# A change to a kernel

A Trainium2 kernel in Tile for eight cores. Each change is traced through the code before it is run; then its result is given, and at the end why.

## The inputs

From the reference program:

~~~python
D_MODEL = 2048
BATCH = 1
SEQ = 256
DEPTH = 2
N_META = 16
BLOCK = 128
FRONT_PAD = (-N_META) % BLOCK
N_A_LAYERS = DEPTH // 2
N_B_LAYERS = DEPTH - N_A_LAYERS
RWKV_HEAD = 64
RWKV_HEADS = D_MODEL // RWKV_HEAD
LORA_DECAY = 96
LORA_ICLR = 96
LORA_VRES = 64
LORA_GATE = 256
SB_HEAD = 128
SB_HEADS = D_MODEL // SB_HEAD
D_FF = -(-8 * D_MODEL // (3 * 256)) * 256
RMS_EPS = 1e-6
GN_EPS = 64e-5
kernel_name = 'hybrid_rwkv7_stickbreaking_yoco'
~~~

The reference program's inputs, by name, type and shape, before any split over the cores:

~~~text
x: bfloat16 [1, 256, 2048]
meta_tokens: bfloat16 [16, 2048]
mix_norm_g: bfloat16 [2, 2048]
ffn_norm_g: bfloat16 [2, 2048]
ffn_w_gate: bfloat16 [2, 2048, 5632]
ffn_w_up: bfloat16 [2, 2048, 5632]
ffn_w_down: bfloat16 [2, 5632, 2048]
rwkv_mu: bfloat16 [1, 6, 2048]
rwkv_w_r: bfloat16 [1, 2048, 2048]
rwkv_w_k: bfloat16 [1, 2048, 2048]
rwkv_w_v: bfloat16 [1, 2048, 2048]
rwkv_w_o: bfloat16 [1, 2048, 2048]
rwkv_dec_w0: bfloat16 [1, 2048]
rwkv_dec_w1: bfloat16 [1, 2048, 96]
rwkv_dec_w2: bfloat16 [1, 96, 2048]
rwkv_a_w0: bfloat16 [1, 2048]
rwkv_a_w1: bfloat16 [1, 2048, 96]
rwkv_a_w2: bfloat16 [1, 96, 2048]
rwkv_g_w1: bfloat16 [1, 2048, 256]
rwkv_g_w2: bfloat16 [1, 256, 2048]
rwkv_k_k: bfloat16 [1, 2048]
rwkv_k_a: bfloat16 [1, 2048]
rwkv_r_k: bfloat16 [1, 32, 64]
rwkv_gn_w: bfloat16 [1, 2048]
rwkv_gn_b: bfloat16 [1, 2048]
rwkv_v_w0: bfloat16 [0, 2048]
rwkv_v_w1: bfloat16 [0, 2048, 64]
rwkv_v_w2: bfloat16 [0, 64, 2048]
kv_norm_g: bfloat16 [2048]
sb_w_k: bfloat16 [2048, 2048]
sb_w_v: bfloat16 [2048, 2048]
sb_k_gain: bfloat16 [128]
sb_w_q: bfloat16 [1, 2048, 2048]
sb_q_gain: bfloat16 [1, 128]
sb_w_o: bfloat16 [1, 2048, 2048]
~~~

## The kernel

This version passes the check below. Parts that the changes do not touch are left out, as marked.

~~~python
import concourse.tile as tile
from concourse import mybir
import concourse.kernels.custom_comms.mesh as mesh
F = mybir.dt.float32
R = mybir.dt.float32r
H = mybir.dt.float16
B = mybir.dt.bfloat16
I32 = mybir.dt.int32
OP = mybir.AluOpType
ACT = mybir.ActivationFunctionType
AXX = mybir.AxisListType.X
AX = ("core_a", "core_b", "hbm")
GROUP = [list(range(8))]
D = 2048
EPS = 1e-6
GN_EPS = 64e-5
E05 = 0.6065306597126334
NMU = 6
(V_MIX, V_FFN, V_W0, V_A0, V_KK, V_KA, V_GNW, V_GNB, V_KVG, V_RK, V_QK) = (6, 8, 10, 11, 12, 13, 14, 15, 16, 17, 18)
NV = 19
def input_shard_spec():
    return {
# ... lines 23 to 53 left out
class Piece:
    def __init__(self, name, t0, n, C, blks):
        self.name, self.t0, self.n, self.C, self.blks = name, t0, n, C, blks
        self.m = n // 8
        self.levels = 6 if C > 64 else 5
def kernel(tc: tile.TileContext, ins: dict, outs: list) -> None:
    nc = tc.nc
    from contextlib import ExitStack
    with ExitStack() as es:
        K(tc, ins, outs, es).run()
def St(lat=None, wait=(), post=None, plat=0, acq=(), rel=(), **cost):
    return {"lat": lat, "wait": wait, "post": post, "plat": plat, "acq": acq, "rel": rel, "cost": cost}
class Weave:
    def __init__(self):
        self.free, self.ev, self.th, self.now = {}, {}, [], 0
        self.bias = {"a": 0, "b": 1500, "": 0}
        self.left = {"ag": 4, "gu": 1, "tm": 1, "scan": 2, "dsrc": 1, "attn": 1}
    def spawn(self, gen, t=None, bias=""):
        th = [gen, self.now if t is None else t, None, bias]
        self.th.append(th)
        self.fetch(th)
    def fetch(self, th):
        try:
            th[2] = next(th[0])
        except StopIteration:
            self.th.remove(th)
    def ready(self, th):
        t = th[1]
        if any(self.left[a] <= 0 for a in th[2]["acq"]):
            return None
        for w in th[2]["wait"]:
            if w not in self.ev:
                return None
            t = max(t, self.ev[w])
        return t
    def run(self):
        while self.th:
# ... lines 91 to 97 left out
            d = th[2]
            s = max([s] + [self.free.get(r, 0) for r in d["cost"] if r != "net"])
            for r, c in d["cost"].items():
                self.free[r] = max(s, self.free.get(r, 0)) + c
            if d["post"]:
                base = self.free["net"] - d["cost"]["net"] if "net" in d["cost"] else s
                self.ev[d["post"]] = base + d["plat"]
            other = [c for r, c in d["cost"].items() if r != "net"]
            self.now = th[1] = s + (d["lat"] if d["lat"] is not None else max(other + [0]))
            for a in d["acq"]:
                self.left[a] -= 1
            self.fetch(th)
            for a in d["rel"]:
                self.left[a] += 1
class K:
    def __init__(self, tc, ins, outs, es):
        self.tc, self.nc, self.ins, self.outs = tc, tc.nc, ins, outs
        self.cp = es.enter_context(tc.sbuf_pool(name="const", bufs=1))
        self.wp = es.enter_context(tc.sbuf_pool(name="wts", bufs=1))
        self.ap = es.enter_context(tc.sbuf_pool(name="act", bufs=1))
        self.pp = es.enter_context(tc.psum_pool(name="ps", bufs=1))
        self.uid = 0
        self.ns = 0
        self.wd = []
        self.A = Piece("a", 0, 144, 72, [(0, 16), (16, 128)])
        self.Bp = Piece("b", 144, 128, 64, [(144, 128)])
    def ps(self, tag="mm", dt=F, bufs=None):
        self.uid += 1
        bufs = bufs or {"mm": 2, "tr": 2}[tag]
        return self.pp.tile([128, 512 if dt in (F, R) else 1024], dt, name=f"ps{self.uid}", tag=tag, bufs=bufs)
    def mm(self, p):
        return self.ps2()[:, 0, :] if p.t0 else self.ps()
    def ps2(self, dt=F):
        self.uid += 1
        return self.pp.tile([128, 2, 512], dt, name=f"ps{self.uid}", tag="sc", bufs=2)
    def sb(self, shape, dt, tag, bufs=1):
        self.uid += 1
        return self.ap.tile(shape, dt, name=f"{tag}_{self.uid}", tag=tag, bufs=bufs)
    def ct(self, shape, dt, name):
        return self.cp.tile(shape, dt, name=name)
    def stream(self):
        self.ns += 1
        return f"s{self.ns % 4}"
    def ag(self, out, in_, pattern="R p f -> S p R f"):
        mesh.tile_mesh_allgather_device(self.tc, out, in_, pattern, replica_groups=GROUP, stream=self.stream())
    def a2a(self, out, in_):
        mesh.tile_mesh_alltoall_device(self.tc, out, in_, replica_groups=GROUP, stream=self.stream())
    def after(self, a, b):
        self.tc.add_manual_dep(a, b.name, mybir.DependencyInfo(mybir.DependencyClass.Sync, mybir.DependencyReason.DATA), reason="paced")
    def wdma(self, out, in_):
        i = self.nc.sync.dma_start(out=out, in_=in_).ins
        if self.gate is not None:
            self.after(i, self.gate)
            self.gate = None
        if len(self.wd) >= 3:
            self.after(i, self.wd[-3])
        self.wd.append(i)
        return i
    def rsqrt(self, out, x, P, m):
        self.nc.gpsimd.tensor_tensor(out, x, self.mhalf[0:P, 0:m], op=OP.pow)
    def consts(self):
# ... lines 159 to 165 left out
        nc.vector.tensor_copy(self.idr[:], idf[:])
        self.idb = self.ct([128, 128], B, "idb")
        nc.vector.tensor_copy(self.idb[:], idf[:])
        self.ones = self.ct([128, 272], F, "onesf")
        nc.vector.memset(self.ones[:], 1.0)
# ... lines 171 to 187 left out
    def masks(self):
        nc, g = self.nc, self.nc.gpsimd
        self.amask = {}
        for p, q0, nk in ((self.A, 16, 144), (self.Bp, 144, 272)):
            mk = self.ct([128, nk], F, "amask" + p.name)
            nc.vector.memset(mk[:], 0.0)
            g.affine_select(mk[:], mk[:], pattern=[[-1, nk]], compare_op=OP.is_gt, fill=-1e30, base=q0, channel_multiplier=1)
            self.amask[p.name] = mk
    def loads_first(self):
        nc, ins = self.nc, self.ins
        self.xrow = self.sb([128, 3, 256], B, "actv", 2)
        nc.sync.dma_start(out=self.xrow[:, 1, :], in_=ins["x"][0, 0:128, :])
        nc.sync.dma_start(out=self.xrow[:, 2, :], in_=ins["x"][0, 128:256, :])
        nc.scalar.dma_start(out=self.xrow[0:16, 0, :], in_=ins["meta_tokens"][:, :])
        va = self.sb([8, 256], B, "W0", 2)
        vr = self.sb([NV - 8, 256], B, "W1", 2)
        q = nc.scalar
        q.dma_start(out=va[V_MIX : V_MIX + 2, :], in_=ins["mix_norm_g"][:, :])
        q.dma_start(out=va[0:NMU, :], in_=ins["rwkv_mu"][0, :, :])
        q.dma_start(out=vr[V_W0 - 8 : V_W0 + 1 - 8, :], in_=ins["rwkv_dec_w0"][:, :])
        q.dma_start(out=vr[V_A0 - 8 : V_A0 + 1 - 8, :], in_=ins["rwkv_a_w0"][:, :])
        q.dma_start(out=vr[V_KK - 8 : V_KK + 1 - 8, :], in_=ins["rwkv_k_k"][:, :])
        q.dma_start(out=vr[V_KA - 8 : V_KA + 1 - 8, :], in_=ins["rwkv_k_a"][:, :])
        q = nc.sync
        q.dma_start(out=vr[V_FFN - 8 : V_FFN + 2 - 8, :], in_=ins["ffn_norm_g"][:, :])
        q.dma_start(out=vr[V_GNW - 8 : V_GNW + 1 - 8, :], in_=ins["rwkv_gn_w"][:, :])
        q.dma_start(out=vr[V_GNB - 8 : V_GNB + 1 - 8, :], in_=ins["rwkv_gn_b"][:, :])
        q.dma_start(out=vr[V_KVG - 8 : V_KVG + 1 - 8, :], in_=ins["kv_norm_g"].rearrange("(o c) -> o c", o=1))
        q.dma_start(out=vr[V_RK - 8 : V_RK + 1 - 8, :], in_=ins["rwkv_r_k"].rearrange("o h k -> o (h k)"))
        q.dma_start(out=vr[V_QK - 8 : V_QK + 1 - 8, 0:128], in_=ins["sb_k_gain"].rearrange("(o c) -> o c", o=1))
        q.dma_start(out=vr[V_QK - 8 : V_QK + 1 - 8, 128:256], in_=ins["sb_q_gain"][:, :])
        self.vrows = (va, vr)
    def loads_weights(self):
        nc, ins = self.nc, self.ins
        q = nc.sync
        self.gate = None
        def col(name, src, tag):
            t = self.wp.tile([128, 16, 256], B, name=name, tag=tag)
            for k in range(4):
                self.wdma(t[:, 4 * k : 4 * k + 4, :], src[k * 512 : k * 512 + 512, :].rearrange("(k p) n -> p k n", p=128))
            return t
        self.col = col
        w1b = self.wp.tile([128, 2, 96], B, name="dw1b")
        q.dma_start(out=w1b[:], in_=ins["rwkv_dec_w1"][0].rearrange("(j p) n -> p j n", p=128))
        self.dw1 = self.wp.tile([128, 2, 96], R, name="dw1")
        nc.scalar.copy(self.dw1[:], w1b[:])
        self.aw1 = self.wp.tile([128, 2, 96], B, name="aw1")
        q.dma_start(out=self.aw1[:], in_=ins["rwkv_a_w1"][0].rearrange("(j p) n -> p j n", p=128))
        self.gw1 = self.wp.tile([128, 2, 256], B, name="gw1")
        q.dma_start(out=self.gw1[:], in_=ins["rwkv_g_w1"][0].rearrange("(j p) n -> p j n", p=128))
        self.w_r = col("w_r", ins["rwkv_w_r"][0], "c0")
        self.w_k = col("w_k", ins["rwkv_w_k"][0], "c1")
        self.w_v = col("w_v", ins["rwkv_w_v"][0], "c2")
        self.dw2 = self.wp.tile([96, 256], B, name="dw2")
        q.dma_start(out=self.dw2[:], in_=ins["rwkv_dec_w2"][0])
        self.aw2 = self.wp.tile([96, 256], B, name="aw2")
        q.dma_start(out=self.aw2[:], in_=ins["rwkv_a_w2"][0])
        self.gw2 = self.wp.tile([128, 2, 256], B, name="gw2")
        q.dma_start(out=self.gw2[:], in_=ins["rwkv_g_w2"][0].rearrange("(j p) n -> p j n", p=128))
        self.w_o = col("w_o", ins["rwkv_w_o"][0], "c3")
        self.ffw = {}
    def loads_rest(self):
        ins = self.ins
        yield St(wait=["pra"])
        self.gate = self.tma
        self.load_ffn(0)
        col = self.col
        self.sk = col("sk", ins["sb_w_k"], "c0")
        self.sv = col("sv", ins["sb_w_v"], "c1")
        self.sq = col("sq", ins["sb_w_q"][0], "c2")
        yield St(wait=["Sb"], post="dn0", plat=17000)
        self.load_down(0)
        self.so = col("so", ins["sb_w_o"][0], "c3")
        self.load_ffn(1)
        self.load_down(1)
    def load_ffn(self, L):
        nc, ins = self.nc, self.ins
        gu = {"gate": [], "up": []}
        for fp, w in ((0, 256), (1, 256), (2, 192)):
            for nm in ("gate", "up"):
                t = self.wp.tile([128, 16, w], B, name=f"{nm}{L}{fp}", tag=f"{nm}{fp}", bufs=1)
                for q in range(4):
                    r0 = q * 512
                    self.wdma(t[:, q * 4 : q * 4 + 4, :], ins["ffn_w_" + nm][L][r0 : r0 + 512, fp * 256 : fp * 256 + w].rearrange("(k p) n -> p k n", p=128))
                gu[nm].append(t)
        self.ffw[L] = [gu, None, []]
    def load_down(self, L):
        dn = self.ffw[L][2]
        for k in range(6):
            dn.append(self.wp.tile([128, 2048], B, name=f"dn{L}{k}", tag=f"dn{k}", bufs=1))
            pr, r0 = (slice(64, 128), 640) if k == 5 else (slice(0, 128), k * 128)
            for c in range(1 if k == 5 else 2):
                w = 2048 if k == 5 else 1024
                self.wdma(dn[k][pr, c * w : c * w + w], self.ins["ffn_w_down"][L][r0 : r0 + pr.stop - pr.start, c * w : c * w + w])
    def half(self, L):
        if self.ffw[L][1] is None:
            gu = self.ffw[L][0]
            half = self.wp.tile([128, 16, 2, 64], B, name=f"guh{L}", tag="guh", bufs=1)
            for i, nm in enumerate(("gate", "up")):
                self.nc.vector.tensor_copy(half[:, :, i, :], gu[nm][2][:, :, 128:192])
            self.ffw[L][1] = half
        return self.ffw[L][1]
    def vec_prep(self):
        nc = self.nc
        self.vec = self.ct([128, 2, NV], F, "vec")
        for i, r0 in enumerate((0, 8)):
            vr = self.vrows[i]
            nv = vr.shape[0]
            p = self.ps("tr", B)
            pv = p[:, 0 : 2 * 32].rearrange("p (j v) -> p j v", j=2)
            for j in range(2):
                nc.tensor.transpose(pv[:, j, 0:nv], vr[:, j * 128 : (j + 1) * 128], self.idb[0:nv, 0:nv])
            nc.scalar.copy(self.vec[:, :, r0 : r0 + nv], pv[:, :, 0:nv])
        v = self.vec
        d = self.ct([128, 2, 4], F, "dvec")
        nc.vector.tensor_scalar(d[:, :, 0:2], v[:, :, V_W0 : V_W0 + 2], 0.5, None, op0=OP.mult)
        nc.vector.tensor_scalar(d[:, :, 2:3], v[:, :, V_KA : V_KA + 1], 0.5, None, op0=OP.mult)
        nc.vector.tensor_scalar(d[:, :, 3:4], v[:, :, V_KA : V_KA + 1], -0.5, 1.0, op0=OP.mult, op1=OP.add)
        self.dvec = d
        s8 = self.ct([128, 2, 5], F, "s8vec")
        nc.vector.tensor_scalar(s8[:, :, 0:2], v[:, :, V_FFN : V_FFN + 2], 2.0**-8, None, op0=OP.mult)
        nc.vector.tensor_scalar(s8[:, :, 2:3], v[:, :, V_KVG : V_KVG + 1], 2.0**-8, None, op0=OP.mult)
        nc.vector.tensor_scalar(s8[:, :, 3:4], v[:, :, V_MIX + 1 : V_MIX + 2], 2.0**-8, None, op0=OP.mult)
        nc.vector.tensor_scalar(s8[:, 1, 4:5], v[:, 1, V_QK : V_QK + 1], 128.0**-0.5, None, op0=OP.mult)
        nc.vector.tensor_copy(s8[:, 0, 4:5], v[:, 0, V_QK : V_QK + 1])
        self.s8 = s8
        self.gnw = v[:, :, V_GNW : V_GNW + 1]
    def start(self):
        nc = self.nc
        st = self.ct([128, 3], F, "st")
        nc.vector.memset(st[:], 0.0)
        for s, rows in ((1, 128), (2, 128), (0, 16)):
            junk = self.sb([128, 256], F, "gus", 2)
            xr = self.xrow[0:rows, s, :]
            nc.vector.scalar_tensor_tensor(junk[0:rows, :], xr, 1.0, xr, op0=OP.mult, op1=OP.mult, accum_out=st[0:rows, s : s + 1])
        se = self.ct([128, 8, 3], F, "se")
        self.ag(se[:], st[:])
        tot = self.ct([128, 3], F, "tot")
        nc.vector.tensor_reduce(tot[:], se[:].rearrange("p r f -> p f r"), AXX, OP.add)
        nc.vector.tensor_scalar(tot[:], tot[:], 1.0 / D, EPS, op0=OP.mult, op1=OP.add)
        rst = self.ct([128, 3], F, "rst")
        self.rsqrt(rst[:], tot[:], 128, 3)
        hr = self.sb([128, 3, 256], R, "dsrc", 1)
        self.hnT = self.sb([128, 2, 273], F, "AR", 2)
        nc.vector.memset(self.hnT[:, :, 0:1], 0.0)
        for s, rows, c0 in ((1, 128, 17), (0, 16, 1), (2, 128, 145)):
            nc.vector.tensor_scalar(hr[0:rows, s, :], self.xrow[0:rows, s, :], rst[0:rows, s : s + 1], None, op0=OP.mult)
            p = self.ps("tr", R)
            for j in range(2):
                nc.tensor.transpose(p[:, j * 128 : j * 128 + rows], hr[0:rows, s, j * 128 : j * 128 + 128], self.idr[0:rows, 0:rows])
            pf = p[:].bitcast(F)
            for j in range(2):
                nc.scalar.activation(self.hnT[:, j, c0 : c0 + rows], pf[:, j * 128 : j * 128 + rows], ACT.Copy, scale=self.vec[:, j, V_MIX : V_MIX + 1])
        self.h = self.ct([128, 2, 272], F, "h")
    def raw_x(self):
        nc = self.nc
        for s, rows, c0 in ((0, 16, 0), (1, 128, 16), (2, 128, 144)):
            p = self.ps("tr", B)
            for j in range(2):
                nc.tensor.transpose(p[:, j * 128 : j * 128 + rows], self.xrow[0:rows, s, j * 128 : j * 128 + 128], self.idb[0:rows, 0:rows])
            nc.scalar.copy(self.h[:, :, c0 : c0 + rows], p[:, 0:256].rearrange("p (j t) -> p j t", j=2)[:, :, 0:rows])
    def mixes(self, p):
        nc, t0, n = self.nc, p.t0, p.n
        nm = p.name
        yield St(dve=2400, act=700, pe=600, net=1500, post="la2a" + nm, plat=3200, lat=2000)
        xx = self.sb([128, 2, n], F, "xx", 1)
        cur = self.hnT[:, :, t0 + 1 : t0 + 1 + n]
        nc.vector.tensor_tensor(xx[:], self.hnT[:, :, t0 : t0 + n], cur, op=OP.subtract)
        def mix(i, dt, tag, bufs):
            m = self.sb([128, 2, n], dt, tag, bufs)
            for j in range(2):
                nc.vector.scalar_tensor_tensor(m[:, j, :], xx[:, j, :], self.vec[:, j, i : i + 1], self.hnT[:, j, t0 + 1 : t0 + 1 + n], op0=OP.mult, op1=OP.add)
            return m
        xw = mix(1, R, "KK01", 1)
        xa = mix(4, H, "KK11", 1)
        xg = mix(5, H, "R0", 2)
        ps1 = self.ps()
        v1 = ps1[:, 0 : 2 * n].rearrange("p (q t) -> p q t", q=2)
        ps2 = self.ps()
        v2 = ps2[:, 0 : 2 * n].rearrange("p (q t) -> p q t", q=2)
        for j in range(2):
            nc.tensor.matmul(v1[0:96, 0, :], self.dw1[:, j, :], xw[:, j, :], start=j == 0, stop=j == 1)
        for j in range(2):
            nc.tensor.matmul(v1[0:96, 1, :], self.aw1[:, j, :], xa[:, j, :], start=j == 0, stop=j == 1)
        for q in range(2):
            for j in range(2):
                nc.tensor.matmul(v2[:, q, :], self.gw1[:, j, q * 128 : q * 128 + 128], xg[:, j, :], start=j == 0, stop=j == 1)
        m = p.m
        W = m + 3 * m // 2
        ls = self.sb([128, 8, W], F, "BKV00", 1)
        nc.vector.memset(ls[96:128, :, :], 0.0)
        lsh = ls[:].bitcast(H)
        nc.vector.tensor_copy(ls[0:96, :, 0:m], v1[0:96, 0, :].rearrange("p (s m) -> p s m", m=m))
        nc.scalar.activation(lsh[0:96, :, 2 * m : 3 * m], v1[0:96, 1, :].rearrange("p (s m) -> p s m", m=m), ACT.Copy)
        nc.vector.tensor_copy(lsh[:, :, 3 * m : 4 * m], v2[:, 0, :].rearrange("p (s m) -> p s m", m=m))
        nc.scalar.activation(lsh[:, :, 4 * m : 5 * m], v2[:, 1, :].rearrange("p (s m) -> p s m", m=m), ACT.Copy)
        ld = self.sb([128, 8, W], F, "BKV10", 1)
        self.a2a(ld[:], ls[:])
        p.E = {}
        def send(i, r):
            mx = mix(i, H, "src", 3)
            e = self.sb([128, 8, 2 * n], H, "ag", 4)
            self.ag(e[:], mx[:].rearrange("p j t -> p (j t)"))
            p.E[r] = e
        yield St(dve=460, net=3200, post="Er" + nm, plat=4200, acq=["ag"])
        send(0, "r")
        yield St(dve=460, net=3200, post="Ek" + nm, plat=4200, acq=["ag"])
        send(2, "k")
        yield St(dve=800, act=700, net=1500, wait=["la2a" + nm], post="LE" + nm, plat=4500)
        ldh = ld[:].bitcast(H)
        sw = self.sb([128, m], F, "lsw", 1)
        sa = self.sb([128, 3 * m], F, "lsa", 1)
        nc.vector.tensor_reduce(sw[:], ld[:, :, 0:m].rearrange("p r m -> p m r"), AXX, OP.add)
        nc.vector.tensor_reduce(sa[:], ldh[:, :, 2 * m : 5 * m].rearrange("p r m -> p m r"), AXX, OP.add)
        la = self.sb([128, 4 * m], H, "lact", 1)
        nc.scalar.activation(la[:, 0:m], sw[:], ACT.Tanh)
        nc.vector.tensor_copy(la[:, m : 2 * m], sa[:, 0:m])
        tg = self.sb([128, 2 * m], F, "ltg", 1)
        nc.scalar.activation(tg[:], sa[:, m : 3 * m], ACT.Tanh, scale=0.5)
        nc.vector.tensor_scalar(la[:, 2 * m : 4 * m], tg[:], 0.5, 0.5, op0=OP.mult, op1=OP.add)
        p.LE = self.sb([128, 8, 4 * m], H, "le", 2)
        self.ag(p.LE[:], la[:])
        yield St(dve=460, net=3200, post="Ev" + nm, plat=4200, acq=["ag"])
        send(3, "v")
    def proj(self, w, e, n, out2, jos=(0, 1)):
        nc = self.nc
        for jo in jos:
            for k in range(16):
                nc.tensor.matmul(out2[:, jo, :], w[:, k, jo * 128 : jo * 128 + 128], e[:, k // 2, (k % 2) * n : (k % 2) * n + n], start=k == 0, stop=k == 15)
    def v2(self, ps, n):
        return ps[:, 0 : 2 * n].rearrange("p (j t) -> p j t", j=2)
    def T(self, p, dt, tag, bufs=1):
        return self.sb([128, 2, p.n], dt, tag, bufs)
    def decay(self, p):
        nc, n, C, m = self.nc, p.n, p.C, p.m
        dv = self.dvec
        nm = p.name
        yield St(pe=300, act=430, lat=900, wait=["LE" + nm])
        LE = p.LE[:].rearrange("p r (q m) -> p r q m", q=4)
        wps = self.v2(self.ps("tr"), n)
        for j in range(2):
            o = wps[:, j, :].rearrange("p (r m) -> p r m", m=m)
            nc.tensor.matmul(o, self.dw2[:, j * 128 : j * 128 + 128], LE[0:96, :, 0, :], start=True, stop=True)
        sw = self.T(p, F, "t1")
        for j in range(2):
            nc.scalar.activation(sw[:, j, :], wps[:, j, :], ACT.Tanh, bias=dv[:, j, 0:1], scale=0.5)
        yield St(pe=300, act=430, dve=220, lat=600)
        aps = self.v2(self.ps("tr"), n)
        for j in range(2):
            o = aps[:, j, :].rearrange("p (r m) -> p r m", m=m)
            nc.tensor.matmul(o, self.aw2[:, j * 128 : j * 128 + 128], LE[0:96, :, 1, :], start=True, stop=True)
        p.sa = self.T(p, F, "t2")
        for j in range(2):
            nc.scalar.activation(p.sa[:, j, :], aps[:, j, :], ACT.Tanh, bias=dv[:, j, 1:2], scale=0.5)
        nc.vector.tensor_scalar(sw[:], sw[:], -0.5 * E05, -0.5 * E05, op0=OP.mult, op1=OP.add)
        yield St(dve=800, lat=1000, acq=["dsrc"])
        dd = self.sb([128, 1168], F, "dsrc", 1)
        cx = dd[:, 0 : 2 * (n + 1)].rearrange("p (j t) -> p j t", j=2)
# ... lines 446 to 448 left out
        yield St(dve=1000, act=700, lat=1800, post="ex" + nm, plat=1800)
        L = 4 * (C + 1)
        v4 = lambda i: dd[:, 290 + i * 292 : 290 + i * 292 + L].rearrange("p (j c t) -> p j c t", j=2, c=2)
        cc, p.ein, p.eiv = v4(0), v4(1), v4(2)
        for c in range(2):
            mid = c * C + C // 2
            nc.vector.tensor_tensor(cc[:, :, c, :], cx[:, :, c * C : c * C + C + 1], cx[:, :, mid : mid + 1].to_broadcast([128, 2, C + 1]), op=OP.subtract)
        nc.scalar.activation(p.ein, cc, ACT.Exp)
        nc.scalar.activation(p.eiv, cc, ACT.Exp, scale=-1.0)
        fs = self.sb([128, 2, 3], F, "fs", 1)
        m0, m1 = C // 2, C + C // 2
        nc.vector.tensor_copy(fs[:, :, 0:1], cx[:, :, m0 : m0 + 1])
        nc.vector.tensor_tensor(fs[:, :, 1:2], cx[:, :, m1 : m1 + 1], cx[:, :, m0 : m0 + 1], op=OP.subtract)
        nc.vector.tensor_tensor(fs[:, :, 2:3], cx[:, :, n : n + 1], cx[:, :, m1 : m1 + 1], op=OP.subtract)
        p.fe = self.sb([128, 2, 3], F, "fe", 2)
        nc.scalar.activation(p.fe[:], fs[:], ACT.Exp)
        yield St(pe=600, act=340, dve=300)
        gps = self.v2(self.ps("tr"), n)
        for j in range(2):
            o = gps[:, j, :].rearrange("p (r m) -> p r m", m=m)
            for q in range(2):
                nc.tensor.matmul(o, self.gw2[:, q, j * 128 : j * 128 + 128], LE[:, :, 2 + q, :], start=q == 0, stop=q == 1)
        p.g = self.T(p, H, "g", 2)
        nc.scalar.activation(p.g[:], gps, ACT.Copy, scale=2.0**-4)
        p.gw = self.T(p, H, "gw", 2)
        for j in range(2):
            nc.vector.tensor_scalar(p.gw[:, j, :], p.g[:, j, :], self.gnw[:, j, :], 1.0 / 64, op0=OP.mult, op1=OP.mult)
        self.w.ev["g" + nm] = self.w.now
    def knorm(self, p):
        nc, n = self.nc, p.n
        nm = p.name
        nb = len(p.blks)
        yield St(pe=300, dve=250, lat=900, wait=["k" + nm], post="kn" + nm)
        sps = self.ps("tr")
        for b, (b0, bn) in enumerate(p.blks):
            for j in range(2):
                nc.tensor.matmul(sps[0:bn, (b * 2 + j) * 2 : (b * 2 + j) * 2 + 2], p.ksq[:, j, b0 - p.t0 : b0 - p.t0 + bn], self.bmr[:, 0:128:64], start=True, stop=True)
        kn = self.sb([128, 4 * nb], F, "kn", 1)
        if nb == 2:
# ... lines 488 to 492 left out
        yield St(pool=400 + 650 * nb, lat=800 + 650 * nb)
        kr = self.sb([128, 4 * nb], F, "kr", 1)
        self.rsqrt(kr[:], kn[:], 128, 4 * nb)
        yield St(act=250 * 2 * nb, dve=370, pe=300, lat=900 + 250 * nb, post="kb" + nm, plat=900 + 250 * nb)
        bps = self.v2(self.ps(), n)
        for b, (b0, bn) in enumerate(p.blks):
            for j in range(2):
                kb = self.sb([128, 128], R, "kb", 2)
                nc.scalar.copy(kb[0:bn, :].rearrange("p (h k) -> p h k", h=2), kr[0:bn, (b * 2 + j) * 2 : (b * 2 + j) * 2 + 2].unsqueeze(2).to_broadcast([bn, 2, 64]))
                o0 = b0 - p.t0
                nc.tensor.matmul(bps[:, j, o0 : o0 + bn], kb[0:bn, :], self.idr[0:bn, 0:bn], start=True, stop=True)
        nc.vector.tensor_tensor(p.kkt[:], p.kkt[:], bps, op=OP.mult)
    def timemix(self, p):
        nc, n, C, m = self.nc, p.n, p.C, p.m
        v, dv = self.vec, self.dvec
        nm = p.name
        c4 = lambda ap: ap.rearrange("p j (c t) -> p j c t", c=2)
        yield St(acq=["tm"])
        self.w.spawn(self.decay(p), None, p.name)
        yield St(pe=2500, act=340, lat=2500, wait=["Er" + nm], rel=["ag"])
        rps = self.v2(self.ps(), n)
        self.proj(self.w_r, p.E["r"], n, rps)
        r = self.T(p, F, "r")
        nc.scalar.activation(r[:], rps, ACT.Copy)
        yield St(pe=2500, act=1200, dve=370, lat=2500, wait=["Ek" + nm], post="k" + nm, plat=3600, rel=["ag"])
        kps = self.v2(self.ps(), n)
# ... lines 519 to 521 left out
        for j in range(2):
            nc.scalar.activation(p.ksq[:, j, :], kps[:, j, :], ACT.Square, scale=v[:, j, V_KK : V_KK + 1])
        for j in range(2):
            nc.scalar.activation(kk[:, j, :], kps[:, j, :], ACT.Copy, scale=v[:, j, V_KK : V_KK + 1])
        kraw = self.T(p, F, "kraw")
        nc.scalar.copy(kraw[:], kps)
        p.kkt = kk
        self.w.spawn(self.knorm(p), None, p.name)
        yield St(pe=2500, act=340, wait=["Ev" + nm], post="T" + nm, rel=["ag"])
        vps = self.v2(self.ps(), n)
        self.proj(self.w_v, p.E["v"], n, vps)
        p.vT = self.T(p, R, "vT", 2)
        nc.scalar.activation(p.vT[:], vps, ACT.Copy)
        yield St(dve=1500, wait=["ex" + nm, "kn" + nm])
        p.AR = self.sb([128, 2, 2, 2, C], R, "AR", 2)
# ... lines 537 to 544 left out
        yield St(dve=1800, wait=["kb" + nm], lat=2000, rel=["dsrc"])
# ... lines 546 to 551 left out
    def bonus(self, p, r, ks):
        nc, n, v = self.nc, p.n, self.vec
        nm = p.name
        yield St(dve=900, pe=300, lat=1200)
# ... lines 556 to 562 left out
        nc.vector.tensor_tensor(p.bon[:], p.vT[:].bitcast(F), ops, op=OP.mult)
        self.w.ev["pr" + nm] = self.w.now
        yield St(dve=600, wait=["g" + nm], post="bon" + nm, plat=700)
        for j in range(2):
            nc.vector.scalar_tensor_tensor(p.bon[:, j, :], p.bon[:, j, :], v[:, j, V_GNB : V_GNB + 1], p.g[:, j, :], op0=OP.add, op1=OP.mult)
    def grams(self, p):
        nc, C = self.nc, p.C
        yield St(acq=["scan"], wait=["LEb", "pr" + p.name])
        p.W, p.KK, p.BKV, p.RB, p.Wb = {}, {}, {}, {}, {}
        nm, first = p.name, p.t0 == 0
        m3 = self.m3
        for c in range(2):
            if first:
                W = self.sb([72, 12 * 72], H, f"W{c}", 2)
            else:
                wb = self.wp.tile([72, 2, 12 * 72], H, name=f"Wb{c}", tag=f"dn{4 + c}", bufs=1)
                p.Wb[c] = wb
                W = wb[:, 1, :]
                bb = self.wp.tile([72, 2, 3, 128], R, name=f"BKVb{c}", tag=f"dn{c}", bufs=1)
                kb = self.wp.tile([72, 2, 4 * 72], R, name=f"KKb{c}", tag=f"dn{2 + c}", bufs=1)
            W = W[0:C, 0 : 12 * C].rearrange("p (j s h t) -> p j s h t", j=2, s=3, h=2)
            RB = self.sb([72, 4 * C], H, f"RB{nm}{c}", 1)
            RB = RB[0:C, 0 : 4 * C].rearrange("p (j h t) -> p j h t", j=2, h=2)
            p.W[c], p.RB[c] = W, RB
            for j in range(2):
                yield St(pe=1200, dve=1000, act=420, lat=1200, rel=["tm"] if c and j else [])
                KK = self.sb([72, 4 * 72], R, f"KK{j}{c}", 1) if first else kb[:, j, :]
                KK = KK[0:C, 0 : 4 * C].rearrange("p (h s t) -> p h s t", h=2, s=2)
# ... lines 591 to 602 left out
                nc.vector.tensor_tensor(KK[:, :, :, :], g1[:, :, 3:5, :], m3[0:C, 0:2, 0:C].unsqueeze(1).to_broadcast([C, 2, 2, C]), op=OP.mult)
                tp = self.ps("tr", R)[0:C, 0:384].rearrange("p (s k) -> p s k", s=3)
                for i, src in enumerate((p.Bt, p.Kt, p.vT)):
                    nc.tensor.transpose(tp[:, i, :], src[:, j, c * C : c * C + C], self.idr[:])
# ... lines 607 to 609 left out
    def invert(self, p):
        nc, C = self.nc, p.C
        for lev in range(p.levels + 1):
            last = lev == p.levels
            for c in range(2):
                yield St(pe=700, act=400 if last else 820, lat=900)
                W = p.W[c]
                q = self.ps2()[0:C, :, 0 : 6 * C].rearrange("p j (s h t) -> p j s h t", s=3, h=2)
                ident = self.idb[0:C, 0:C]
                for j in range(2):
                    for h in range(2):
                        Y, YT = W[:, j, 1, h, :], W[:, j, 0, h, :]
# ... lines 622 to 631 left out
                N = self.sb([72, 12 * 72], H, f"W{c}", 2) if p.t0 == 0 else p.Wb[c][:, lev % 2, :]
                N = N[0:C, 0 : 12 * C].rearrange("p (j s h t) -> p j s h t", j=2, s=3, h=2)
# ... lines 634 to 636 left out
    def chain(self, p):
        nc, C = self.nc, p.C
        nm = p.name
        first = p.t0 == 0
        if first:
            S = None
        else:
            yield St(dve=300, wait=["Sa"])
            S = self.sb([128, 2, 128], R, "S", 3)
# ... lines 646 to 648 left out
        for c in range(2):
# ... lines 650 to 695 left out
            S = Sn
    def ynorm(self, p, c, y):
        nc, C = self.nc, p.C
        sm = self.sb([72, 4], F, "sm", 2)
        yield St(dve=700, lat=900, wait=[] if p.t0 == 0 else ["Eya"])
        nc.vector.tensor_reduce(sm[0:C], y[0:C], AXX, OP.add)
        yc = y
        smb = sm[0:C].unsqueeze(2).to_broadcast([C, 4, 64])
        nc.vector.scalar_tensor_tensor(yc[0:C], smb, -1.0 / 64, y[0:C], op0=OP.mult, op1=OP.add)
        yield St(act=310, dve=600, lat=1400)
        sq = self.sb([72, 4, 64], F, "ysq", 1)
        nc.scalar.activation(sq[0:C], yc[0:C], ACT.Square, scale=1.0 / 64)
        vr = self.sb([72, 4], F, "vr", 2)
        nc.vector.tensor_reduce(vr[0:C], sq[0:C], AXX, OP.add)
        nc.vector.tensor_scalar(vr[0:C], vr[0:C], 1.0 / 64, GN_EPS, op0=OP.mult, op1=OP.add)
        yield St(pool=800, lat=1200)
        rs = self.sb([72, 4], F, "yrs", 2)
        self.rsqrt(rs[0:C], vr[0:C], C, 4)
        yield St(dve=340, lat=500, post=f"yn{p.name}{c}", plat=500)
# ... lines 715 to 717 left out
    def yout(self, p):
        nc, n, C = self.nc, p.n, p.C
        nm = p.name
        yield St(wait=["yn" + nm + "0", "yn" + nm + "1", "bon" + nm], pe=300, dve=800, net=3200, post="Ey" + nm, plat=4300, lat=1000, acq=["ag"])
        tpr = self.v2(self.ps("tr", R), n)
        for c in range(2):
# ... lines 724 to 729 left out
        e = self.sb([128, 8, 2 * n], H, "ag", 4)
        self.ag(e[:], yo[:].rearrange("p j t -> p (j t)"))
        p.Ey = e
    def send1(self, h, n, vi, eng):
        nc = self.nc
        s = self.sb([128, 2, n], H, "src", 3)
        for j in range(2):
            if eng == "act":
                nc.scalar.activation(s[:, j, :], h[:, j, :], ACT.Copy, scale=self.s8[:, j, vi : vi + 1])
            else:
                nc.vector.tensor_scalar(s[:, j, :], h[:, j, :], self.s8[:, j, vi : vi + 1], None, op0=OP.mult)
        e = self.sb([128, 8, 2 * n], H, "ag", 4)
        self.ag(e[:], s[:].rearrange("p j t -> p (j t)"))
        return e
    def stats(self, p, h, n, blks, key, rbc=True):
        nc = self.nc
        yield St(act=340, lat=700)
# ... lines 747 to 749 left out
        yield St(pe=200, dve=250, net=1500, post=key + "st", plat=3500, lat=1000)
        sps = self.ps("tr")
# ... lines 752 to 762 left out
        yield St(dve=500, pool=700, lat=1700, wait=[key + "st"])
# ... lines 764 to 768 left out
        yield St(dve=200, lat=300, post=key + "rs", plat=300)
# ... lines 770 to 776 left out
        ps = self.ps("tr")
# ... lines 778 to 787 left out
    def wo(self, p):
        nc, n = self.nc, p.n
        nm = p.name
        yield St(pe=2500, dve=430, lat=3200, wait=["Ey" + nm], rel=["ag"])
        ps = self.v2(self.ps(), n)
        self.proj(self.w_o, p.Ey, n, ps)
        hs = self.h[:, :, p.t0 : p.t0 + n]
        nc.vector.scalar_tensor_tensor(hs, ps, 16.0, hs, op0=OP.mult, op1=OP.add)
        yield St(act=430, net=3200, post="Eh0" + nm, plat=4300, lat=430, acq=["ag"])
        p.Eh = self.send1(hs, n, 0, "act")
        self.w.spawn(self.stats(p, hs, n, p.blks, "rb0" + nm), None, p.name)
    def gateup(self, L, p, n):
        nc = self.nc
        nm = p.name
# ... lines 802 to 808 left out
        def fin(f, s, th):
            nc.vector.scalar_tensor_tensor(th[:], th[:], 1.0, s[:, 0, :], op0=OP.add, op1=OP.mult)
            nc.vector.scalar_tensor_tensor(a[:, f, :], th[:], 0.5 * 2.0**-6, s[:, 1, :], op0=OP.mult, op1=OP.mult)
        for f in range(5):
            for i, g in enumerate(("gate", "up")):
                lw = [f"gu0b{f // 2}"] if L else []
                yield St(pe=8 * (n / 1.95 + 2), wait=[f"Eh{L}{nm}"] + lw, acq=["gu"] if i == 0 and f == 0 else [])
                if i == 0:
                    if f == 4:
# ... lines 818 to 833 left out
        yield St(pe=16 * (n / 1.95 + 2), dve=700, act=300, lat=16 * (n / 1.95 + 2) + 1400, rel=["ag", "gu"], post=f"gu{L}{nm}2", plat=12500)
        half = self.ffw[L][1]
        ps = self.mm(p)
# ... lines 837 to 847 left out
    def down0(self, p):
        nc, n = self.nc, p.n
        nm = p.name
        dn = self.ffw[0][2]
        a = p.act
        G = 3
        for i, m0 in enumerate(range(0, 16, G)):
            g = min(G, 16 - m0)
            if i == 0:
                yield St(acq=["dsrc"], wait=["dn0"])
                src = self.sb([128, 16, n], H, "dsrc", 1)
            yield St(pe=g * 6 * (n / 1.95 + 2), **{("act", "dve")[i % 2]: 460}, lat=g * 6 * (n / 1.95 + 2))
# ... lines 860 to 869 left out
        yield St(lat=400, net=3200, post="a0" + nm, plat=4300, acq=["ag"], rel=["dsrc"])
        e = self.sb([128, 8, 2 * n], H, "ag", 4)
# ... lines 872 to 874 left out
        yield St(wait=["a0" + nm], pe=1300, dve=430, lat=2100, rel=["ag"])
        ps = self.mm(p)
        for r in range(8):
            nc.tensor.matmul(ps[:, 0 : 2 * n], self.idb[:], e[:, r, :], start=r == 0, stop=r == 7)
        hs = self.h[:, :, p.t0 : p.t0 + n]
        nc.vector.scalar_tensor_tensor(hs, self.v2(ps, n), 64.0, hs, op0=OP.mult, op1=OP.add)
        yield St(act=430, net=3200, post="Ekv" + nm, plat=4300, lat=0, acq=["ag"])
        p.Ekv = self.send1(hs, n, 2, "act")
        yield St(dve=430, net=3200, post="Eq" + nm, plat=4300, lat=0, acq=["ag"])
        p.Eq = self.send1(hs, n, 3, "dve")
        self.w.spawn(self.stats(p, hs, n, p.blks, "kv" + nm, False), None, p.name)
    def qkv(self, p):
        nc, n = self.nc, p.n
        nm = p.name
        s8 = self.s8
        qo = n - 128
        yield St(pe=2500, act=340, wait=["Ekv" + nm, "Tb", "Eyb"], post="kp" + nm, plat=3100, acq=["attn"])
        kps = self.v2(self.mm(p), n)
        self.proj(self.sk, p.Ekv, n, kps)
        kf = self.T(p, F, "kk")
        nc.scalar.activation(kf[:], kps, ACT.Copy)
        self.w.spawn(self.kfin(p, kf), None, p.name)
        yield St(pe=2200, act=340, wait=["Eq" + nm], post="qp" + nm, plat=2800, rel=["ag"])
        qps = self.mm(p)[:, 0:256].rearrange("p (j t) -> p j t", j=2)
        for jo in range(2):
            for k in range(16):
                c0 = (k % 2) * n
                nc.tensor.matmul(qps[:, jo, :], self.sq[:, k, jo * 128 : jo * 128 + 128], p.Eq[:, k // 2, c0 + qo : c0 + n], start=k == 0, stop=k == 15)
        sq = self.sb([128, 2, n], R, "r", 1)
        nc.scalar.activation(sq[:, :, 0:128], qps, ACT.Square)
# ... lines 905 to 907 left out
        yield St(pe=2500, act=340, lat=3200, rel=["ag"])
        vps = self.v2(self.mm(p), n)
        self.proj(self.sv, p.Ekv, n, vps)
        vt = self.sb([128, 2, n], B, "kraw", 1)
        nc.scalar.activation(vt[:], vps, ACT.Copy)
        yield St(pe=300, dve=300, wait=["kv" + nm + "rs"], post="v" + nm, plat=700)
        o = 0
        for b, (b0, bn) in enumerate(p.blks):
            blk = {0: 0, 16: 1, 144: 2}[b0]
            tp = self.ps("tr", B)
            for j in range(2):
                nc.tensor.transpose(tp[0:bn, j * 128 : j * 128 + 128], vt[:, j, o : o + bn], self.idb[:])
            nc.vector.tensor_scalar(self.vtok[0:bn, blk, :], tp[0:bn, 0:256], p.rs2[0:bn, b : b + 1], None, op0=OP.mult)
            o += bn
    def kfin(self, p, kf):
        nc, n, nm = self.nc, p.n, p.name
        nb = len(p.blks)
        yield St(act=340, wait=["kp" + nm, "kv" + nm + "rs"], dve=100, lat=700)
        p.eps = self.sb([128, nb], F, "qeps", 2)
        nc.vector.tensor_scalar(p.eps[:], p.ms2[:], EPS / 65536.0, None, op0=OP.mult)
        self.w.ev["eps" + nm] = self.w.now
        sq = self.sb([128, 2, n], R, "sqr", 1)
        nc.scalar.activation(sq[:], kf[:], ACT.Square)
        yield St(pe=200, dve=300, lat=800)
        tps = self.ps("tr")
        o = 0
        kt = self.sb([128, nb, 2], F, "kst", 2)
        if nb == 2:
            nc.vector.memset(kt[:], 1.0)
        for b, (_, bn) in enumerate(p.blks):
            for j in range(2):
                nc.tensor.matmul(tps[0:bn, 4 * b + 2 * j : 4 * b + 2 * j + 2], sq[:, j, o : o + bn], self.oner[:, 0:2], start=True, stop=True)
            nc.vector.tensor_scalar(kt[0:bn, b, :], tps[0:bn, 4 * b : 4 * b + 4 : 2], 1.0 / 128, p.eps[0:bn, b : b + 1], op0=OP.mult, op1=OP.add)
            o += bn
        yield St(pool=800, lat=1200)
        kr = self.sb([128, nb * 2], F, "krs", 2)
        self.rsqrt(kr[:], kt[:].rearrange("p b j -> p (b j)"), 128, nb * 2)
        yield St(dve=2000, pe=500, post="kf" + nm, plat=2500)
        rbt = self.sb([128, 2, n], F, "xx", 1)
        for j in range(2):
            rb = self.bcast(kr, [j, 2 + j], p.blks, n, None, rbt[:, j, :])
            nc.vector.scalar_tensor_tensor(self.k16[:, j, p.t0 : p.t0 + n], kf[:, j, :], self.s8[:, 0, 4:5], rb, op0=OP.mult, op1=OP.mult)
    def qfin(self, p, sq):
        nc, nm = self.nc, p.name
        nb = len(p.blks)
        yield St(pe=200, dve=100, wait=["qp" + nm, "eps" + nm], lat=700)
        tps = self.ps("tr")
        for j in range(2):
            nc.tensor.matmul(tps[:, 2 * j : 2 * j + 2], sq[:, j, 0:128], self.oner[:, 0:2], start=True, stop=True)
        qt = self.sb([128, 2], F, "qst", 2)
        nc.vector.tensor_scalar(qt[:], tps[:, 0:4:2], 1.0 / 128, p.eps[:, nb - 1 : nb], op0=OP.mult, op1=OP.add)
        yield St(pool=600, lat=1000, post="qf" + nm, plat=1000)
        p.qr = self.sb([128, 2], F, "qrs", 2)
        self.rsqrt(p.qr[:], qt[:], 128, 2)
    def attn(self, p):
        nc, nm = self.nc, p.name
        nk = p.t0 + p.n
        blks = self.A.blks + (self.Bp.blks if p.t0 else [])
        ob = self.sb([128, 2, 128], B, "src", 3)
        J = range(2)
        d = (nk / 0.96 + 70) * 1.0
        a = (nk / 1.2 + 95) * 1.0
        yield St(wait=["kf" + nm, "qf" + nm], pe=300, dve=2 * d, act=2 * a, lat=d + a + 600)
# ... lines 971 to 978 left out
        yield St(act=4 * a + 1300, lat=2 * a + 300)
        for j in J:
            nc.scalar.activation(ab[j][:], ab[j][:], ACT.Exp, scale=-1.0)
        for j in J:
            nc.scalar.activation(ab[j][:], ab[j][:], ACT.Ln, bias=1.0)
        yield St(dve=d * 8, lat=d * 8)
# ... lines 985 to 989 left out
        for j in J:
            nc.vector.tensor_tensor(zm[j][:], zm[j][:], ic[j][:], op=OP.subtract)
        for j in J:
            w[j] = self.sb([128, nk], B, "W0", 2)
            nc.scalar.activation(w[j][:], zm[j][:], ACT.Exp)
        yield St(pe=1200, dve=900, act=600, wait=["v" + nm], net=2900, post="Eo" + nm, plat=4500, lat=1500, acq=["ag"], rel=["attn"])
        for j in J:
            tp = self.ps("tr", B)
            wT = self.sb([128, 3, 128], B, "W1", 2)
            for b, (b0, bn) in enumerate(blks):
                nc.tensor.transpose(tp[0:bn, b * 128 : b * 128 + 128], w[j][:, b0 : b0 + bn], self.idb[:])
            nc.vector.tensor_copy(wT[0:16, 0, :], tp[0:16, 0:128])
            nc.vector.tensor_copy(wT[:, 1 : len(blks), :], tp[:, 128 : len(blks) * 128].rearrange("p (b q) -> p b q", q=128))
            op = self.mm(p)[:, 0:128]
            for b, (b0, bn) in enumerate(blks):
                nc.tensor.matmul(op, self.vtok[0:bn, b, j * 128 : j * 128 + 128], wT[0:bn, b, :], start=b == 0, stop=b == len(blks) - 1)
            nc.scalar.activation(ob[:, j, :], op, ACT.Copy)
        p.Eo = self.sb([128, 8, 256], B, "ag", 4)
        self.ag(p.Eo[:], ob[:].rearrange("p j t -> p (j t)"))
    def so_(self, p):
        nc, nm = self.nc, p.name
        yield St(wait=["Eo" + nm, "Eh0b"], pe=2200, dve=400, lat=2900, rel=["ag"])
        ps = self.v2(self.mm(p), 128)
        self.proj(self.so, p.Eo, 128, ps)
        c0 = p.t0 + p.n - 128
        hs = self.h[:, :, c0 : c0 + 128]
        nc.vector.tensor_tensor(hs, ps, hs, op=OP.add)
        yield St(act=430, net=2900, post="Eh1" + nm, plat=4100, lat=430, acq=["ag"])
        p.Eh = self.send1(hs, 128, 1, "act")
        self.w.spawn(self.stats(p, hs, 128, [(c0, 128)], "rb1" + nm), None, p.name)
        yield St(pe=300, dve=340)
        tp = self.ps("tr")
        for j in range(2):
            nc.tensor.transpose(tp[:, j * 128 : j * 128 + 128], self.h[:, j, c0 : c0 + 128], self.idf[:])
        p.htok = self.sb([128, 256], F, "y", 2)
        nc.vector.tensor_copy(p.htok[:], tp[:, 0:256])
    def down1(self, p):
        nc, nm = self.nc, p.name
        dn = self.ffw[1][2]
        a = p.act
        yield St(acq=["dsrc"], wait=["dn1"])
        src = self.sb([128, 8, 256], H, "dsrc", 1)
        for m in range(4):
            yield St(pe=1580, **{("act", "dve")[m % 2]: 600}, lat=1580)
            ps = self.mm(p)
            for k in range(6):
                pr = slice(64, 128) if k == 5 else slice(0, 128)
                nc.tensor.matmul(ps[:], a[pr, k, :], dn[k][pr, m * 512 : m * 512 + 512], start=k == 0, stop=k == 5)
            o = src[:, 2 * m : 2 * m + 2, :].rearrange("p s f -> p (s f)")
            if m % 2 == 0:
                nc.scalar.activation(o, ps[:], ACT.Copy)
            else:
                nc.vector.tensor_copy(o, ps[:])
        yield St(lat=500, net=2900, post="a1" + nm, plat=4300, acq=["ag"], rel=["dsrc"])
        e = self.sb([128, 8, 256], H, "ag", 4)
        self.a2a(e[:], src[:])
        yield St(wait=["a1" + nm], pe=1200, dve=400, lat=2000)
        ps = self.mm(p)
        for r in range(8):
            nc.tensor.matmul(ps[:, 0:256], self.idb[:], e[:, r, :], start=r == 0, stop=r == 7)
        fo = self.sb([128, 256], B, "UH", 2)
        nc.vector.scalar_tensor_tensor(fo[:], ps[:, 0:256], 64.0, p.htok[:], op0=OP.mult, op1=OP.add)
        eo = self.sb([128, 8, 256], B, "ag", 4)
        self.ag(eo[:], fo[:])
        t0 = 0 if p.t0 == 0 else 128
        nc.sync.dma_start(out=self.outs[0][0, t0 : t0 + 128, :], in_=eo[:].rearrange("p r f -> p (r f)"))
    def piece(self, p):
        yield from self.mixes(p)
        yield from self.timemix(p)
        yield from self.grams(p)
        self.w.bias[p.name] = -3000 if p.t0 else 0
        yield from self.invert(p)
        yield from self.chain(p)
        yield from self.yout(p)
        yield from self.wo(p)
        self.w.bias[p.name] = 0 if p.t0 else 0
        yield from self.gateup(0, p, p.n)
        yield from self.down0(p)
        if self.k16 is None:
            self.k16 = self.sb([128, 2, 272], H, "KK01", 1)
            self.vtok = self.sb([128, 3, 256], B, "BKV11", 1)
        yield from self.qkv(p)
        yield from self.attn(p)
        yield from self.so_(p)
        yield from self.gateup(1, p, 128)
        yield from self.down1(p)
    def run(self):
        self.k16 = None
        self.w = Weave()
        self.loads_first()
        self.consts()
        self.loads_weights()
        E = mybir.EngineType
        self.vec_prep()
        self.start()
        self.w.spawn(self.piece(self.A), 0, "a")
        self.w.spawn(self.late(), t=34000)
        self.w.spawn(self.loads_rest(), t=0)
        self.w.spawn(self.piece(self.Bp), 3000, "b")
        self.w.run()
    def late(self):
        yield St(dve=1500, pe=600)
        self.raw_x()
        self.masks()
~~~

## The check

Each version is built for the chip and then run in the instruction-level simulator with its race detector on. The run must end, and the outputs must be finite and agree with the reference within bounds. A version can fail by a data race, a semaphore race, a deadlock, NaN or inf, wrong values, a read of memory that it has not written, or a refusal by the build. The simulator fills memory that was never written with NaN and refuses most reads of bytes that still belong to an earlier tile. Tile gives a tile its slot at its first write; tiles of one tag take their slots in the order in which the code first writes them, while other ready work may be reordered; a deadlock over slots is found when the kernel is built.

## Change 1, to the kernel above

~~~diff
--- before.py
+++ after.py
@@ -230,7 +230,7 @@
         w1b = self.wp.tile([128, 2, 96], B, name="dw1b")
         q.dma_start(out=w1b[:], in_=ins["rwkv_dec_w1"][0].rearrange("(j p) n -> p j n", p=128))
         self.dw1 = self.wp.tile([128, 2, 96], R, name="dw1")
-        nc.scalar.copy(self.dw1[:], w1b[:])
+        self.w1b = w1b
         self.aw1 = self.wp.tile([128, 2, 96], B, name="aw1")
         q.dma_start(out=self.aw1[:], in_=ins["rwkv_a_w1"][0].rearrange("(j p) n -> p j n", p=128))
         self.gw1 = self.wp.tile([128, 2, 256], B, name="gw1")
@@ -290,14 +290,20 @@
     def vec_prep(self):
         nc = self.nc
         self.vec = self.ct([128, 2, NV], F, "vec")
-        for i, r0 in enumerate((0, 8)):
-            vr = self.vrows[i]
-            nv = vr.shape[0]
-            p = self.ps("tr", B)
-            pv = p[:, 0 : 2 * 32].rearrange("p (j v) -> p j v", j=2)
-            for j in range(2):
-                nc.tensor.transpose(pv[:, j, 0:nv], vr[:, j * 128 : (j + 1) * 128], self.idb[0:nv, 0:nv])
-            nc.scalar.copy(self.vec[:, :, r0 : r0 + nv], pv[:, :, 0:nv])
+        self.vec_part(0, 0)
+    def vec_part(self, i, r0):
+        nc = self.nc
+        vr = self.vrows[i]
+        nv = vr.shape[0]
+        p = self.ps("tr", B)
+        pv = p[:, 0 : 2 * 32].rearrange("p (j v) -> p j v", j=2)
+        for j in range(2):
+            nc.tensor.transpose(pv[:, j, 0:nv], vr[:, j * 128 : (j + 1) * 128], self.idb[0:nv, 0:nv])
+        nc.scalar.copy(self.vec[:, :, r0 : r0 + nv], pv[:, :, 0:nv])
+    def vec_rest(self):
+        nc = self.nc
+        nc.scalar.copy(self.dw1[:], self.w1b[:])
+        self.vec_part(1, 8)
         v = self.vec
         d = self.ct([128, 2, 4], F, "dvec")
         nc.vector.tensor_scalar(d[:, :, 0:2], v[:, :, V_W0 : V_W0 + 2], 0.5, None, op0=OP.mult)
@@ -331,13 +337,15 @@
         self.hnT = self.sb([128, 2, 273], F, "AR", 2)
         nc.vector.memset(self.hnT[:, :, 0:1], 0.0)
         for s, rows, c0 in ((1, 128, 17), (0, 16, 1), (2, 128, 145)):
-            nc.vector.tensor_scalar(hr[0:rows, s, :], self.xrow[0:rows, s, :], rst[0:rows, s : s + 1], None, op0=OP.mult)
+            self.last_dve = nc.vector.tensor_scalar(hr[0:rows, s, :], self.xrow[0:rows, s, :], rst[0:rows, s : s + 1], None, op0=OP.mult).ins
             p = self.ps("tr", R)
             for j in range(2):
                 nc.tensor.transpose(p[:, j * 128 : j * 128 + rows], hr[0:rows, s, j * 128 : j * 128 + 128], self.idr[0:rows, 0:rows])
             pf = p[:].bitcast(F)
             for j in range(2):
-                nc.scalar.activation(self.hnT[:, j, c0 : c0 + rows], pf[:, j * 128 : j * 128 + rows], ACT.Copy, scale=self.vec[:, j, V_MIX : V_MIX + 1])
+                ev = nc.scalar.activation(self.hnT[:, j, c0 : c0 + rows], pf[:, j * 128 : j * 128 + rows], ACT.Copy, scale=self.vec[:, j, V_MIX : V_MIX + 1])
+                if s == 0:
+                    self.last_act = ev.ins
         self.h = self.ct([128, 2, 272], F, "h")
     def raw_x(self):
         nc = self.nc
@@ -349,15 +357,23 @@
     def mixes(self, p):
         nc, t0, n = self.nc, p.t0, p.n
         nm = p.name
-        yield St(dve=2400, act=700, pe=600, net=1500, post="la2a" + nm, plat=3200, lat=2000)
-        xx = self.sb([128, 2, n], F, "xx", 1)
+        p.E = {}
+        def mix(i, dt, tag, bufs):
+            m = self.sb([128, 2, n], dt, tag, bufs)
+            for j in range(2):
+                nc.vector.scalar_tensor_tensor(m[:, j, :], xx[:, j, :], self.vec[:, j, i : i + 1], self.hnT[:, j, t0 + 1 : t0 + 1 + n], op0=OP.mult, op1=OP.add)
+            return m
+        def send(i, r):
+            mx = mix(i, H, "src", 3)
+            e = self.sb([128, 8, 2 * n], H, "ag", 4)
+            self.ag(e[:], mx[:].rearrange("p j t -> p (j t)"))
+            p.E[r] = e
+        yield St(dve=830, net=3200, post="Er" + nm, plat=4200, acq=["ag"])
+        xx = self.sb([128, 2, n], F, "KK10" if p.t0 else "xx", 1)
         cur = self.hnT[:, :, t0 + 1 : t0 + 1 + n]
         nc.vector.tensor_tensor(xx[:], self.hnT[:, :, t0 : t0 + n], cur, op=OP.subtract)
-        def mix(i, dt, tag, bufs):
-            m = self.sb([128, 2, n], dt, tag, bufs)
-            for j in range(2):
-                nc.vector.scalar_tensor_tensor(m[:, j, :], xx[:, j, :], self.vec[:, j, i : i + 1], self.hnT[:, j, t0 + 1 : t0 + 1 + n], op0=OP.mult, op1=OP.add)
-            return m
+        send(0, "r")
+        yield St(dve=2000, act=700, pe=600, net=1500, post="la2a" + nm, plat=3200, lat=2000)
         xw = mix(1, R, "KK01", 1)
         xa = mix(4, H, "KK11", 1)
         xg = mix(5, H, "R0", 2)
@@ -383,14 +399,6 @@
         nc.scalar.activation(lsh[:, :, 4 * m : 5 * m], v2[:, 1, :].rearrange("p (s m) -> p s m", m=m), ACT.Copy)
         ld = self.sb([128, 8, W], F, "BKV10", 1)
         self.a2a(ld[:], ls[:])
-        p.E = {}
-        def send(i, r):
-            mx = mix(i, H, "src", 3)
-            e = self.sb([128, 8, 2 * n], H, "ag", 4)
-            self.ag(e[:], mx[:].rearrange("p j t -> p (j t)"))
-            p.E[r] = e
-        yield St(dve=460, net=3200, post="Er" + nm, plat=4200, acq=["ag"])
-        send(0, "r")
         yield St(dve=460, net=3200, post="Ek" + nm, plat=4200, acq=["ag"])
         send(2, "k")
         yield St(dve=800, act=700, net=1500, wait=["la2a" + nm], post="LE" + nm, plat=4500)
@@ -1082,6 +1090,8 @@
         E = mybir.EngineType
         self.vec_prep()
         self.start()
+        with self.tc.issue_after(self.last_act), self.tc.issue_after(self.last_dve):
+            self.vec_rest()
         self.w.spawn(self.piece(self.A), 0, "a")
         self.w.spawn(self.late(), t=34000)
         self.w.spawn(self.loads_rest(), t=0)
~~~

### Trace

1. The diff, hunk by hunk.
 - `loads_weights`: the `nc.scalar.copy(self.dw1[:], w1b[:])` goes; `self.w1b` keeps the bf16 tile.
 - `vec_prep` now transposes only `vrows[0]` into `vec[:, :, 0:8]`. `vec_rest` does the `dw1` copy, `vrows[1]` into columns 8:19, then `dvec`, `s8` and `gnw`. A "tr" PSUM tile moves behind the three of `start`.
 - `start` stores `last_dve` and `last_act`.
 - `mixes`: the r mix and its allgather come first; the xx of piece b moves from tag "xx" to tag "KK10"; the step costs change.
 - `run`: `vec_rest` is traced under two `issue_after` blocks, before the spawns.

2. Does anything in `start` read a name or bytes that only `vec_rest` writes? `start` reads `self.vec[:, j, V_MIX : V_MIX + 1]`, column 6. `va` holds rows 0:8: `va[0:NMU]` is the mu rows 0 to 5 and `va[V_MIX : V_MIX + 2]` is rows 6 and 7. `vec_part(0, 0)` writes columns 0:8 from an 8-row tile. `rsqrt` uses `mhalf` and the transposes use `idr`, neither of which the diff moves. Column 6 is therefore written under that name before its read.

3. Who writes `dw1`, `dvec`, `s8`, `gnw` and vec columns 8 to 18 before use? `vr` has 11 rows, so `r0 : r0 + nv` is 8:19 and fills the tile. The first reader of `dw1` is the second step of `mixes`, and the others come in `decay`, `timemix` and later. `spawn` advances a generator only to its first yield, and `run` calls `vec_rest` before any spawn. The order of tracing is write, then read.

4. Are the moved operands legal? `dw1` is copied SBUF bf16 to SBUF float32r by ScalarE, as before. The transposes put bf16 into a bf16 PSUM tile: `pv[:, j, 0:nv]` starts at element 0 or 32, which is byte 0 or 64. With nv = 11 the count is odd. The Trainium skill's PSUM page says a 2-byte PE transpose writes two slots as a word and zeroes the half after a last odd element; here that half is element 11 or 43, which the copy of `pv[:, :, 0:nv]` does not read. The zero for j = 0 falls short of element 32, so it harms nothing.

5. Can the `issue_after` edges form a cycle with the "tr" slots? Writers in code order are vec_part(0), s=1, s=0, s=2, vec_rest, with bufs=2. The fifth tile needs an earlier tile's evacuation, which is in `start` on ScalarE. `last_act` is the j = 1 evacuation of s = 0; `last_dve` is the `hr` scaling of s = 2, the last trip. Neither needs `dw1`, `dvec` or `s8`. The ScalarE copies and VectorE operations of `vec_rest` merely follow them; the PE transposes get no edge. All arrows point from `vec_rest` back to `start`.

6. Do the held inputs survive the delay? `w1b` is in `wp` under its own name. `vr` occupies tag "W1" with two buffers, next asked for by piece a's `grams`; its release depends on the vec_rest transposes, traced far earlier. `self.xrow` is not touched.

7. Closures in `mixes`: `mix` names `xx` before its assignment in the text. It is first called by `send(0, "r")`, after `xx = self.sb(...)`, so the cell is bound. `p.E = {}` now precedes all sends, and nothing clears `p.E["r"]` afterwards.

8. Can the cooperative scheduler starve on "ag" = 4? Each piece needs three units (r, k, v) before `timemix` releases one; two for a and two for b would stall both. The picking lines of `Weave.run` are left out; the printed data give bias 1500 to b.
 - a Er at 0: time 830, dve 830, net 3200, left 3.
 - a lora at 830: time 2830, dve 2830, net 4700, `la2aa` = 3200 + 3200 = 6400.
 - a Ek at 2830: time 3290, dve 3290, net 7900, left 2.
 - a LE must wait until 6400; b stands at 3000 + 1500 = 4500 and goes: Er starts at 3290, time 4120, left 1.
 - b lora at 4120 (5620 biased): time 6120.
 - b Ek would be 7620 biased; a LE at 6400 precedes it, time 7200.
 - a Ev at 7200 is ahead of 7620 and takes the last unit.
 - a Er of `timemix` at 7660 releases one, and b Ek follows.
 With the bias used as a penalty the stall does not occur; the margin is 420. The printed lines do not show otherwise.

9. The new trace order puts b's lora step before a's LE step. Are single-buffer tags crossed? "KK01", "KK11" and "BKV00" of a are read by a's matmuls and `a2a`, which are traced before b's writes. "BKV10" differs: b's `ld` is first written by b's `a2a`, while a's `ld` is still to be read by `tensor_reduce(sw[:], ld[:, :, 0:m]...)`, traced later.

10. Does that crossing deadlock or race? b's receive waits for the release of a's `ld`, which depends on all its accessors, a's two reduces among them. Those reduces need a's `a2a`, plus `sw` and `sa`, the first tiles of their tags in the printed code. None needs b's `ld` or b's `ls`. No VectorE instruction traced between b's `a2a` and a's reduces reads b's `ld`; b's own reduces come after a's. The reduces can be issued while b's receive is held. a's LE allgather goes on stream s3 and b's `a2a` on s2 (start s1, a Er s2, a a2a s3, a Ek s0, b Er s1, b a2a s2, a LE s3), so even a stream order ties nothing back. It closes as a delay.

11. "KK10" for b's xx: bytes 2 * 128 * 4 = 1024, against 72-row tiles of 4 * 72 * 4 = 1152, so the slot does not grow in bytes. The next printed writer is a's `grams` with j = 1, c = 0, gated by `wait=["LEb", "pra"]`. b's last xx reader is the v mix, after LE. If it is traced after a's KK10 write, that write waits for the v mix, whose needs are `hnT`, xx and one of three "src" slots. A "src" slot frees once an allgather has sent, and b's k gather needs an "ag" slot freed by a's r projection, which precedes `grams`. No need leads back to KK10. Left-out lines may use KK10 too, but they are not judged.

12. Does a's xx under "xx" stay sound? a's v mix is its last reader, and b no longer takes that tag here; `rbt` in `kfin` comes much later. This is what makes the early b Er safe from waiting on a's v mix.

13. "ag" tiles: first writes are a r, a k, b r, a v, filling four slots. b k comes fifth and waits for the projection that reads a r, which the scheduler traced before it. "src" writes a r, a k, b r, a v rotate through three slots, each freed by its own gather. "R0" has two buffers for the two xg tiles.

14. Weighing: values are computed by the same formulas with the same operands, so no numeric change arises. The riskiest new access is b's `self.a2a(ld[:], ls[:])` ahead of a's reads of the previous BKV10 tile; it is closed by the release that depends on `tensor_reduce(sw[:], ...)` and `tensor_reduce(sa[:], ...)`, neither of which depends on b. The narrow "ag" margin in the scheduler is the residual risk. The forecast is that the version passes.

Verdict before the run: it passes the check (chance of passing: 80 in 100).

### Result

The version passed the check.

## Why change 1 passed

A near version deadlocked:

~~~text
concourse.bass_interp.DeadlockException: Deadlock detected!
Tile dsrc_130_944 (needed by I-945, InstMemset from kernel.py::454) is waiting for a slot of tag 'dsrc' of pool 'act' (bufs=1); all of that tag's slots are held by dsrc_72_561.
Tile xx_26_304 (needed by I-305, InstTensorTensor from kernel.py::374) is waiting for a slot of tag 'xx' of pool 'act' (bufs=1); all of that tag's slots are held by xx_14_247.
Tile sk_655 (needed by I-657, InstDMACopy from kernel.py::148) is waiting for a slot of tag 'c0' of pool 'wts' (bufs=1); all of that tag's slots are held by w_r_158.
If the tiles on a line above must be live at the same time, raise bufs= for their tag or give some of them another tag.
[cut]
~~~

From that version to this one:

~~~diff
--- before.py
+++ after.py
@@ -370,5 +370,5 @@
             p.E[r] = e
         yield St(dve=830, net=3200, post="Er" + nm, plat=4200, acq=["ag"])
-        xx = self.sb([128, 2, n], F, "xx", 1)
+        xx = self.sb([128, 2, n], F, "KK10" if p.t0 else "xx", 1)
         cur = self.hnT[:, :, t0 + 1 : t0 + 1 + n]
         nc.vector.tensor_tensor(xx[:], self.hnT[:, :, t0 : t0 + n], cur, op=OP.subtract)
~~~

The riskiest point is b's early `Er` step. It is traced before a's v mix, the last reader of a's `xx`. The line that keeps it right is `xx = self.sb([128, 2, n], F, "KK10" if p.t0 else "xx", 1)`.

The near version used "xx" for both pieces, and its message says `xx_26_304` waits for the one slot, held by `xx_14_247`. The uids fix the order. After a's xx 14 come 15 and 16 (r), 17 to 23 (lora), 24 and 25 (k), so 26 is b's xx, ahead of a's LE and v.

The message names only the slot; the cycle follows from the printed lines and the check's rule on code order: b's subtract waits for a's v mix to release `xx_14`. That mix writes a "src" tile, which must follow b's r "src" tile in code order, and b's r mix reads b's xx. The "c0" and "dsrc" lines would be consequences.

The deciding rule is the check's: tiles of one tag are first written in code order. "KK10" is next written, in printed lines, by a's `grams`, behind `wait=["LEb", "pr" + p.name]`. By then a's three "ag" units are back, so b's v mix is not starved.

Before the change, by the printed costs and the bias as a penalty, a's v step came at 4120 against b's 4500.

On a chip. No chip run of this version is shown, and a pass in the simulator leaves that open.

The trace in hindsight. The forecast was right. Step 12 decided it: b leaving "xx" is what spares the early b `Er` a wait on a's v mix. It did not follow that wait to a cycle through "src", and step 14 ranked "BKV10" as riskiest instead; the near version's message points to xx.

Recounted: 6400, 7200 and 7620, the margin of 420, 1024 against 1152 bytes, and the streams.

Step 8 rested on a guess about the left-out picking lines of `Weave.run`. The uid 26 in the message supports its order up to b's `Er`; a's v before b's k is not shown by it. The pass settles the "ag" and "BKV10" doubts for this build.

To carry over. When a step moves ahead in interleaved generators that share a one-buffer tag, find the last reader of the earlier tile and check whether that reader writes a tile of another shared tag whose code-order predecessor needs the new tile.
